# A change to a kernel

A Trainium2 kernel in Tile. Each change is traced through the code before it is run; then its result is given, and at the end why.

## The inputs

From the reference program:

~~~python
D_MODEL = 1024
BATCH = 1
SEQ = 128
DEPTH = 2
DEC_BATCH = 1
DEC_SEQ = 1024
PAST_LEN = 128
EPS = 1e-6
NEG_INF = -1e30
GRID_W = 64
N_A_LAYERS = (DEPTH + 1) // 2
N_C_LAYERS = DEPTH // 2
H_A = 4
DK_A = 128
DV_A = 128
A_KEY = H_A * DK_A
A_WIDTH = H_A * DV_A
HGRN_CHUNK = 32
H_B = 8
DH_B = 64
B_WIDTH = H_B * DH_B
NA_KH = 8
NA_KW = 16
NA_COL_BLOCK = 16
NA_BAND = NA_COL_BLOCK + NA_KW
NA_N_COL_BLOCKS = GRID_W // NA_COL_BLOCK
CTX_Q_BLOCK = 128
EVEN_SPLITS = (A_KEY, A_KEY, A_KEY, A_WIDTH, A_WIDTH, B_WIDTH, B_WIDTH, B_WIDTH, B_WIDTH)
EVEN_IN = 3 * A_KEY + 2 * A_WIDTH + 4 * B_WIDTH
W_C = 1024
H_C = 8
BW_C = W_C // H_C
CONV_W = 4
RG_C = 8.0
kernel_name = 'bidir_hgrn2_natten_rglru_prefix_dit_step'
~~~

The reference program's inputs, by name, type and shape:

~~~text
x_prompt: float32 [1, 128, 1024]
x_sample: float32 [1, 1024, 1024]
state_hgrn: float32 [1, 1, 2, 4, 128, 128]
cache_na_k: float32 [1, 1, 8, 128, 64]
cache_na_v: float32 [1, 1, 8, 128, 64]
state_rglru: float32 [1, 1, 2, 1024]
c: float32 [1, 1024]
c_ctx: float32 [1024]
norm_gain: float32 [2, 1024]
w_mod: float32 [2, 1024, 3072]
b_mod: float32 [2, 3072]
w_in_even: float32 [1, 1024, 4608]
w_out_even: float32 [1, 1024, 1024]
hgrn_lb_logits: float32 [2, 2, 512]
hgrn_out_gain: float32 [1, 4, 128]
na_rel_bias: float32 [1, 8, 15, 31]
w_in_odd: float32 [1, 1024, 2048]
w_out_odd: float32 [1, 1024, 1024]
conv_w: float32 [1, 4, 1024]
conv_b: float32 [1, 1024]
rg_gate_w: float32 [1, 2, 2, 8, 128, 128]
rg_gate_b: float32 [1, 2, 2, 1024]
rg_lambda: float32 [1, 2, 1024]
final_gain: float32 [1024]
~~~

## The kernel

This version passes the check below. Parts that the changes do not touch are left out, as marked.

~~~python
from contextlib import ExitStack
import concourse.bass as bass
import concourse.tile as tile
from concourse import mybir
from concourse._compat import with_exitstack
F32 = mybir.dt.float32
F32R = mybir.dt.float32r
BF = mybir.dt.bfloat16
I32 = mybir.dt.int32
AF = mybir.ActivationFunctionType
OP = mybir.AluOpType
AX = mybir.AxisListType
D = 1024
T = 1152
NCH = 3
CW = 384
EPS = 1e-6
SLAB = 1160
SM = {}
_o = 0
for _n, _w in (("cond", 16), ("ng", 16), ("logit", 16), ("ogain", 4), ("convw", 32), ("convb", 8),
               ("gateb", 32), ("lam", 16), ("s0", 16)):
    SM[_n] = (_o, _o + _w)
    _o += _w
NSM = _o
@with_exitstack
def trunk_kernel(ctx: ExitStack, tc: tile.TileContext, x, wm0, wm, bmr, wfe, wv, woe, wfo, woo, rgw, sm, st0,
                 kct, vcd, bias, msk, amask, cst, fg, y_out, ost, ok, ov, orl):
    nc = tc.nc
    const = ctx.enter_context(tc.tile_pool(name="const", bufs=1))
    mp = ctx.enter_context(tc.tile_pool(name="minis", bufs=72))
    sp = ctx.enter_context(tc.tile_pool(name="slabs", bufs=20))
    pp = ctx.enter_context(tc.tile_pool(name="psum", bufs=1, space=bass.MemoryType.PSUM))
    dp = ctx.enter_context(tc.tile_pool(name="scratch", bufs=1, space=bass.MemoryType.DRAM))
    V, A, G, PE = nc.vector, nc.scalar, nc.gpsimd, nc.tensor
    def mini(name, dt=F32):
        return mp.tile([128, CW], dt, name=name, tag="mini")
    def slab(name, shape=(128, T), dt=F32):
        return sp.tile(list(shape), dt, name=name, tag="slab")
    PB = {"mm": 3, "a": 2, "b": 2, "o": 1}
    def psum(tag, shape=(128, 512)):
        return pp.tile(list(shape), F32, name="ps_" + tag, tag=tag, bufs=PB[tag])
    def load(out, in_):
        return nc.sync.dma_start(out=out, in_=in_)
    def store(out, in_):
        return nc.sync.dma_start(out=out, in_=in_)
    chain = {"load": None, "set": None, "users": []}
    SETS = {AF.Sigmoid: (2,), AF.Exp: (6, 0), AF.Ln: (6,), AF.Tanh: (0,), AF.Sqrt: (3,)}
    def after(i, names):
        for n in names:
            tc.add_manual_dep(i, n, mybir.DependencyInfo(
                mybir.DependencyClass.NoSync, mybir.DependencyReason.DATA), reason="table order")
    def act(out, in_, func, **kw):
        if func in SETS and chain["set"] not in SETS[func]:
            ld = mybir.InstLoadActFuncSet(name=nc.get_next_instruction_name(), engine=nc.scalar.engine,
                                          act_func_set_id=SETS[func][0], ins=[], outs=[])
            nc.scalar.add_instruction(ld)
            after(ld, chain["users"])
            chain.update(load=ld.name, set=SETS[func][0], users=[])
        i = A.activation(out, in_, func, **kw)
        if func in SETS:
            after(i.ins, [chain["load"]])
            chain["users"].append(i.ins.name)
        return i
    smt = const.tile([128, NSM], F32, name="smt")
    load(smt, sm)
    cs = const.tile([128, 128], F32, name="cs")
    load(cs, cst)
    ident = cs
    am = const.tile([128, 256], I32, name="am")
    scm = const.tile([128, CW], BF, name="scm")
    epst = const.tile([128, 1], F32, name="epst")
    nhalf = const.tile([128, 1], F32, name="nhalf")
    vbc = const.tile([128, 512], F32, name="vbc")
    condS = const.tile([128, 8, 32], F32, name="condS")
    modA = [const.tile([128, 8, 2], F32, name=f"modA{l}") for l in range(2)]
    modB = [const.tile([128, 8, 2], F32, name=f"modB{l}") for l in range(2)]
    lbt = const.tile([128, 8], F32, name="lbt")
    oml = const.tile([128, 8], F32, name="oml")
    rgc = const.tile([128, 16], F32, name="rgc")
    nrgc = const.tile([128, 16], F32, name="nrgc")
    hgb = const.tile([128, 32], F32, name="hgb")
    rgfin = const.tile([128, 16], F32, name="rgfin")
    gate_d = dp.tile([2, 2, 1024], F32, name="gate_d")
    x1_d = dp.tile([9, 128, 1024], F32, name="x1_d")
    vb_d = dp.tile([8, 128, 512], F32, name="vb_d")
    def smc(n, i=None, j=None):
        a, b = SM[n]
        if i is None:
            return smt[:, a:b]
        return smt[:, a + i:a + (i + 1 if j is None else j)]
    V.memset(epst, EPS)
    V.memset(nhalf, -0.5)
    V.memset(scm, 1.0)
    V.memset(scm[:, 0:CW:64], 0.0)
    V.memset(condS, 0.0)
    csig = const.tile([128, 16], F32, name="csig")
    act(csig, smc("cond"), AF.Sigmoid)
    V.tensor_tensor(condS[:, :, 0:2], csig.rearrange("p (k c) -> p k c", c=2),
                    smc("cond").rearrange("p (k c) -> p k c", c=2), OP.mult)
    lg = smc("logit").rearrange("p (d w h) -> p d w h", d=2, w=2)
    t8 = [const.tile([128, 2, 4], F32, name=f"t8{i}") for i in range(3)]
    V.tensor_tensor(t8[0], lg[:, :, 0], lg[:, :, 1], OP.max)
    V.tensor_tensor(t8[1], lg[:, :, 0], t8[0], OP.subtract)
    V.tensor_tensor(t8[2], lg[:, :, 1], t8[0], OP.subtract)
    act(t8[1], t8[1], AF.Exp)
    act(t8[2], t8[2], AF.Exp)
    V.tensor_tensor(t8[0], t8[1], t8[2], OP.add)
    V.reciprocal(t8[0], t8[0])
    V.tensor_tensor(lbt.rearrange("p (d h) -> p d h", d=2), t8[1], t8[0], OP.mult)
    V.tensor_scalar(oml, lbt, -1.0, 1.0, OP.mult, OP.add)
    sp_t = [const.tile([128, 16], F32, name=f"sp{i}") for i in range(4)]
    lam = smc("lam")
    V.tensor_scalar(sp_t[0], lam, -1.0, None, OP.mult)
    V.tensor_tensor(sp_t[1], lam, sp_t[0], OP.max)
    act(sp_t[1], sp_t[1], AF.Exp, scale=-1.0)
    V.tensor_scalar(sp_t[2], sp_t[1], 2.0, None, OP.add)
    V.reciprocal(sp_t[2], sp_t[2])
    V.tensor_tensor(sp_t[1], sp_t[1], sp_t[2], OP.mult)
    V.tensor_tensor(sp_t[2], sp_t[1], sp_t[1], OP.mult)
    V.memset(sp_t[3], 1.0 / 17)
    for n in (15, 13, 11, 9, 7, 5, 3, 1):
        V.tensor_tensor(sp_t[3], sp_t[3], sp_t[2], OP.mult)
        V.tensor_scalar(sp_t[3], sp_t[3], 1.0 / n, None, OP.add)
    V.tensor_tensor(sp_t[3], sp_t[3], sp_t[1], OP.mult)
    V.tensor_scalar(sp_t[3], sp_t[3], 2.0, None, OP.mult)
    V.tensor_scalar(sp_t[0], sp_t[0], 0.0, None, OP.max)
    V.tensor_tensor(sp_t[3], sp_t[3], sp_t[0], OP.add)
    V.tensor_scalar(rgc, sp_t[3], 4.0, None, OP.mult)
    V.tensor_scalar(nrgc, sp_t[3], -4.0, None, OP.mult)
    V.tensor_scalar(hgb, smc("gateb"), 0.5, None, OP.mult)
    ORD1 = [0, 1, 2, 3]
    for j in range(4):
        ORD1 += [8 + j, 4 + j]
    ORD1 += [12, 13, 14, 15]
    wsrc = [wfe[i] for i in range(4)] + [wv[0, 0, 0], wv[0, 0, 1]] + [wfe[i] for i in range(4, 8)] \
        + [wv[0, 1, 0], wv[0, 1, 1]] \
        + [wfe[i] for i in range(8, 16)] + [wv[1, b, kh] for b in range(2) for kh in range(2)] \
        + [wfe[i] for i in range(16, 28)] + [woe[k] for k in range(8)] + [wfo[i] for i in ORD1] \
        + [woo[k] for k in range(8)]
    IVA = (4, 10)
    IH = (0, 6, 12, 16)
    IVB, IP, IWE, IFO, IWO = 20, 24, 36, 44, 60
    raw, split = {}, {}
    wstate = {"l": 0, "s": 0}
    def w_load(upto):
        while wstate["l"] <= min(upto, len(wsrc) - 1):
            i = wstate["l"]
            raw[i] = slab("wraw", (128, 1024))
            s = wsrc[i]
            load(raw[i], s.rearrange("p k n -> p (k n)") if len(s.shape) == 3 else s)
            wstate["l"] += 1
    def do_split(r, name, lo_eng=None):
        n = r.shape[1]
        hi, lo = slab(name + "h", (128, n), F32R), slab(name + "l", (128, n), F32R)
        act(hi, r, AF.Copy)
        (lo_eng or G).tensor_tensor(lo, r, hi.bitcast(F32), OP.subtract)
        return hi, lo
    def w_split(upto, lo_eng=None):
        w_load(upto)
        while wstate["s"] <= min(upto, len(wsrc) - 1):
            i = wstate["s"]
            split[i] = do_split(raw.pop(i), "w", lo_eng)
            wstate["s"] += 1
    def w_get(i, la_load, la_split):
        w_split(i)
        w_split(i + la_split)
        w_load(i + la_load)
        return split[i]
    rows = {}
    def mod_load(g, ks):
        for k in ks:
            for hf in range(2):
                t = slab("wm", (128, 1024))
                load(t, wm[g - 1, k, :, hf * 1024:(hf + 1) * 1024])
                rows[g, k, hf] = t
    def mod_row(g):
        t = slab("bmrow", (128, 512))
        ap = bass.AP(tensor=bmr.tensor, offset=bmr.offset + g * 2048, ap=[[512, 4], [0, 32], [1, 512]])
        load(t, ap)
        return t
    def mod_mm(g, ps, ks):
        for k in ks:
            for b in range(4):
                PE.matmul(ps[32 * b:32 * b + 32, :], condS[:, k, :],
                          rows[g, k, b // 2][:, (b % 2) * 512:(b % 2 + 1) * 512],
                          start=(k == 0), stop=(k == 7), skip_group_check=True)
    def mod_evac(g, ps, bm):
        R = slab("modR", (128, 512))
        V.tensor_tensor(R, ps, bm, OP.add)
        return R
    def mod_feat(R, tag):
        pt = psum(tag)
        for j in range(4):
            PE.transpose(pt[:, j * 128:(j + 1) * 128], R[:, j * 128:(j + 1) * 128], ident)
        return pt.rearrange("p (j g c) -> p g j c", j=4, c=32)
    def set_B(l, ptv, g0):
        V.tensor_copy(modB[l].rearrange("p (g j) c -> p g j c", g=2), ptv[:, g0:g0 + 2, :, 0:2])
    def set_A(l, ptv, g0):
        gn = smc("ng", 8 * l, 8 * l + 8).rearrange("p (g j) -> p g j", g=2)
        for g in range(2):
            V.scalar_tensor_tensor(modA[l].rearrange("p (g j) c -> p g j c", g=2)[:, g], ptv[:, g0 + g, :, 0:2],
                                   1.0, gn[:, g][:, :, None].to_broadcast([128, 4, 2]), op0=OP.add, op1=OP.mult)
    def gate_rows(l, R, g0):
        for b in range(2):
            store(gate_d[l, :, b * 512:(b + 1) * 512], R[32 * (g0 + b):32 * (g0 + b) + 2, :])
    hT = {}
    def stats(xt, junk, cuts=(0, D)):
        ss = const.tile([128, 6], F32, name="ss", bufs=4)
        for i, (p, q) in enumerate(zip(cuts, cuts[1:])):
            act(junk[:, p:q], xt[:, p:q], AF.Square, scale=1.0 / 32, accum_out=ss[:, i:i + 1])
            if i == 0:
                V.tensor_scalar(ss[:, 4:5], ss[:, 0:1], EPS, None, OP.add)
            else:
                V.tensor_tensor(ss[:, 4:5], ss[:, 4:5], ss[:, i:i + 1], OP.add)
        G.tensor_tensor(ss[:, 5:6], ss[:, 4:5], nhalf, OP.pow)
        return ss[:, 5:6]
    def norm_tile(xt, junk=None, cuts=(0, D)):
        rs = stats(xt, slab("junk", (128, 1024)) if junk is None else junk, cuts)
        out = []
        for a in (0, 384, 768):
            n = min(384, D - a)
            t = mini("xn")[:, 0:n]
            V.tensor_scalar(t, xt[:, a:a + n], rs, None, OP.mult)
            out.append(t)
        return out
    def to_hT(l, c, k, xn, tag, lo_eng=None):
        pt = psum(tag)
        for i in range(3):
            PE.transpose(pt[:, i * 128:(i + 1) * 128], xn[i][k // 3][:, (k % 3) * 128:(k % 3 + 1) * 128], ident)
        tmp = mini("htmp")
        segs = [(0, 128, 0), (128, CW, 1)] if c == 0 else [(0, CW, 1)]
        for a, b, cd in segs:
            V.tensor_scalar(tmp[:, a:b], pt[:, a:b], modA[l][:, k, cd:cd + 1], modB[l][:, k, cd:cd + 1],
                            OP.mult, OP.add)
        hi, lo = mini("hTh", F32R), mini("hTl", F32R)
        act(hi, tmp, AF.Copy)
        (lo_eng or G).tensor_tensor(lo, tmp, hi.bitcast(F32), OP.subtract)
        hT[k, c] = (hi, lo)
    def to_hT2(l, c, ks, xn, tag):
        pts = {}
        for k in ks:
            pts[k] = psum(tag)
            for i in range(3):
                PE.transpose(pts[k][:, i * 128:(i + 1) * 128], xn[i][k // 3][:, (k % 3) * 128:(k % 3 + 1) * 128],
                             ident)
        tmp = {k: mini("htmp") for k in ks}
        segs = [(0, 128, 0), (128, CW, 1)] if c == 0 else [(0, CW, 1)]
        for k in ks:
            for a, b, cd in segs:
                V.tensor_scalar(tmp[k][:, a:b], pts[k][:, a:b], modA[l][:, k, cd:cd + 1], modB[l][:, k, cd:cd + 1],
                                OP.mult, OP.add)
        for k in ks:
            hT[k, c] = (mini("hTh", F32R), mini("hTl", F32R))
            act(hT[k, c][0], tmp[k], AF.Copy)
        for k in ks:
            V.tensor_tensor(hT[k, c][1], tmp[k], hT[k, c][0].bitcast(F32), OP.subtract)
    ucount = [0]
    def mm_f(o, i, c, k):
        wh, wl = split[i]
        hh, hl = hT[k, c]
        w1, w2 = wh[:, k * 128:(k + 1) * 128], wl[:, k * 128:(k + 1) * 128]
        PE.matmul(o, w1, hh, start=(k == 0), stop=False)
        PE.matmul(o, w1, hl, start=False, stop=False)
        PE.matmul(o, w2, hh, start=False, stop=(k == 7))
    def unit_f(i, c, tag=None):
        ucount[0] += 1
        ps = psum(tag or ("o" if i >= IFO and ucount[0] % 4 == 0 else "mm"))
        o = ps[:, :CW]
        for k in range(8):
            mm_f(o, i, c, k)
        return o
    def unit_v(i, t):
        ps = psum("mm")
        o = ps[:, :256]
        c, tt = divmod(t, 3)
        for k in range(8):
            hh, hl = hT[k, c]
            hh, hl = hh[:, tt * 128:(tt + 1) * 128], hl[:, tt * 128:(tt + 1) * 128]
            wh, wl = split[i + k // 4]
            w1, w2 = wh[:, (k % 4) * 256:(k % 4 + 1) * 256], wl[:, (k % 4) * 256:(k % 4 + 1) * 256]
            PE.matmul(o, hh, w1, start=(k == 0), stop=False)
            PE.matmul(o, hh, w2, start=False, stop=False)
            PE.matmul(o, hl, w1, start=False, stop=(k == 7))
        return o
    agenda = {}
    clock = {"u": 0}
    def at(u, f, *a):
        agenda.setdefault(u, []).append((f, a))
    def tick():
        u = clock["u"]
        for f, a in agenda.pop(u, []):
            f(*a)
        clock["u"] = u + 1
    va = {}
    yT = {}
    HQ, HS, HK = {}, {}, {}
    def gate_evac(key, o, twice=False):
        t = mini("yT")
        if twice:
            act(t, o, AF.Tanh, scale=0.5)
            V.scalar_tensor_tensor(t, t, 1.0, o, op0=OP.add, op1=OP.mult)
        else:
            act(t, o, AF.Sigmoid)
            V.tensor_tensor(t, o, t, OP.mult)
        yT[key] = t
    def head_evac(h, n, c, o):
        if n == 0:
            HQ[h, c] = mini("q")
            act(HQ[h, c], o, AF.Copy)
        elif n < 3:
            if (h, n - 1) not in HS:
                HS[h, n - 1] = slab("s")
            act(HS[h, n - 1][:, c * CW:(c + 1) * CW], o, AF.Sigmoid)
            HK[h, n - 1, c] = mini("kp")
            act(HK[h, n - 1, c], o, AF.Sigmoid, scale=-1.0)
        else:
            gate_evac((h, c), o)
    bm0 = mod_row(0)
    xs = {}
    def x_load(ts):
        for t in ts:
            xs[t] = slab("xt", (128, 1024))
            load(xs[t], x[t])
    def mod0_load(jj):
        for kk in range(4):
            rows[jj, kk] = slab("wm", (128, 1024))
            load(rows[jj, kk], wm0[jj, :, kk * 1024:(kk + 1) * 1024])
# ... lines 329 to 333 left out
    xn0 = [norm_tile(xs.pop(t)) for t in range(3)]
    ng0 = smc("ng", 0, 8)
    acc0 = [psum(t) for t in ("mm", "mm", "mm", "o")]
    pieces = []
    for jj in range(4):
        pm = psum("a")
        for kk in range(4):
            for k in (2 * kk, 2 * kk + 1):
                for b in range(4):
                    PE.matmul(pm[32 * b:32 * b + 32, 0:128], condS[:, k, :],
                              rows[jj, kk][:, (k % 2) * 512 + b * 128:(k % 2) * 512 + (b + 1) * 128],
                              start=(k == 0), stop=(k == 7), skip_group_check=True)
            if kk < 3:
                for n, k in pieces[kk * len(pieces) // 3:(kk + 1) * len(pieces) // 3]:
                    mm_f(acc0[n][:, :CW], n, 0, k)
        R = mini("modR0")[:, 0:128]
        V.tensor_tensor(R, pm[:, 0:128], bm0[:, jj * 128:(jj + 1) * 128], OP.add)
        if jj < 2:
            w_split(jj + 1, V)
# ... lines 353 to 358 left out
        elif jj == 2:
            x_load(range(6, 9))
        pt = psum("a")
        PE.transpose(pt[:, 0:128], R, ident)
        ptv = pt[:, 0:128].rearrange("p (s k c) -> p s k c", s=2, k=2)
        kz = slice(2 * jj, 2 * jj + 2)
        V.tensor_copy(modB[0][:, kz, :], ptv[:, 0, :, 0:2])
        V.scalar_tensor_tensor(modA[0][:, kz, :], ptv[:, 1, :, 0:2], 1.0,
                               ng0[:, kz][:, :, None].to_broadcast([128, 2, 2]), op0=OP.add, op1=OP.mult)
        to_hT2(0, 0, (2 * jj, 2 * jj + 1), xn0, "b")
        if jj == 2:
# ... lines 370 to 379 left out
    head_evac(0, 2, 0, acc0[2][:, :CW])
    acc1 = [psum("mm"), psum("mm"), psum("mm")]
    for kk in range(4):
        to_hT2(0, 1, (2 * kk, 2 * kk + 1), xn1, "b")
# ... lines 384 to 408 left out
    HC, HA, HT, HP, HAT, HEX, HO = {}, {}, {}, {}, {}, {}, {}
    def ew1(h, d):
        i = d * 4 + h
        s = HS.pop((h, d))
        act(s, s, AF.Ln, scale=oml[:, i:i + 1], bias=lbt[:, i:i + 1])
# ... lines 414 to 418 left out
        anc = const.tile([128, 18], F32, name="anc", bufs=2)
        ex = const.tile([128, 28], F32, name="ex", bufs=4)
# ... lines 421 to 435 left out
    def ew1x(h, d):
        s, ex = HA[h, d], HEX[h, d]
        C = slab("eb")
        act(C, s, AF.Exp)
        act(s, s, AF.Exp, scale=-1.0)
        act(ex[:, 0:19], ex[:, 0:19], AF.Exp)
        HC[h, d] = C
# ... lines 443 to 463 left out
    def qt(h, d, c, r, n=128):
        if d == 0:
            return HC[h, 0][:, c * CW + r * n:c * CW + (r + 1) * n]
        return HQ[h, c][:, r * n:(r + 1) * n]
# ... lines 468 to 496 left out
    def ew3(h, d):
        a, ex, f = HA[h, d], HEX[h, d], d
        a3 = a.rearrange("p (t s) -> p t s", s=128)
        G.tensor_tensor(a3, a3, ex[:, 1 - f:18:2, None].to_broadcast([128, 9, 128]), OP.mult)
        for c in range(3):
            qv = HC[h, 0][:, c * CW:(c + 1) * CW] if d == 0 else HQ[h, c]
            q4 = qv.rearrange("p (t e s) -> p t e s", e=2, s=64)[:, :, 1 - f, :]
            V.tensor_tensor(q4, q4, ex[:, 6 * c + f:6 * c + 6:2, None].to_broadcast([128, 3, 64]), OP.mult)
    def ktrans(h, d):
        a = HA.pop((h, d))
        kt = slab("kt", (128, 9, 128))
        for t0, n in ((0, 4), (4, 4), (8, 1)):
            pb = psum("b")
            for t in range(n):
                PE.transpose(pb[:, t * 128:(t + 1) * 128], a[:, (t0 + t) * 128:(t0 + t + 1) * 128], ident)
            act(kt[:, t0:t0 + n, :].rearrange("p t d -> p (t d)"), pb[:, :n * 128], AF.Copy)
        HT[h, d] = kt
    def kv(h, d, gi):
        seq = [0] + (list(range(1, 8)) if d == 0 else list(range(8, 1, -1)))
        if gi == 0:
# ... lines 517 to 535 left out
    def o_chunk(h, c):
# ... lines 537 to 544 left out
        on, sq = mini("on"), mini("osq")
        ss = const.tile([128, 8], F32, name="oss", bufs=3)
# ... lines 547 to 554 left out
    def o_trans(h, c):
        on = HO.pop((h, c))
        pt = psum("a")
        for r in range(3):
            z = slice(r * 128, (r + 1) * 128)
            PE.transpose(pt[:, z], on[:, z], ident)
        V.scalar_tensor_tensor(yT[h, c], pt[:, :CW], smc("ogain", h), yT[h, c], op0=OP.mult, op1=OP.mult)
    def o_done(h, c):
        if c == 2:
            for d in range(2):
                HP.pop((h, d))
                HEX.pop((h, d))
            HC.pop((h, 0))
            HAT.pop((h, 0))
            va.pop(h)
            for cc in range(3):
                HQ.pop((h, cc))
    def s0_load(h):
        for d in range(2):
            S0[h, d] = mini("st0")[:, 0:128]
            load(S0[h, d], st0[:, d * 4 + h, :])
    STEP = [0, 1, 3, 4, 7, 9, 10, 11, 13, 15, 17, 20, 21, 21]
    def head(h, first=None):
        i0 = IH[h]
        U = clock["u"] + (15 if h == 0 else 12)
# ... lines 580 to 609 left out
    BS = (0, 8, 24, 32)
    def vb_unit(b, t):
        o = unit_v(IVB + 2 * b, t)
        if t == 0:
            dst = vbc[:, b * 256:(b + 1) * 256]
        else:
            if (t - 1) // 2 not in vbt:
                vbt[(t - 1) // 2] = slab("vbt", (128, 2, 512))
            dst = vbt[(t - 1) // 2][:, (t - 1) % 2, b * 256:(b + 1) * 256]
        with tc.high_priority(200):
            act(dst, o, AF.Copy)
        tick()
    def band_copy(Rg):
        src = vbt.pop(Rg)
        store(vb_d[2 * Rg:2 * Rg + 2].rearrange("t p f -> p t f"), src)
        v0 = vb_d[2 * Rg]
        for jp in range(2):
            t = slab("vband", (128, 2, 512))
            vband[Rg, jp] = t
            for jj in range(2):
                load(t[:, jj, :], bass.AP(tensor=v0.tensor, offset=v0.offset + BS[2 * jp + jj] * 512,
                                          ap=[[64 * 512, 4], [512, 32], [1, 512]]))
# ... lines 632 to 643 left out
    def mod_step(g, k):
        if k == 0:
            mst["ps"] = psum("a")
        mod_mm(g, mst["ps"], [k])
        rows.pop((g, k, 0))
        rows.pop((g, k, 1))
# ... lines 650 to 653 left out
        if k == 7:
            R = mod_evac(g, mst["ps"], mod_row(g))
# ... lines 656 to 662 left out
    def rows_of(c):
        out, o0, end = [], 128 if c == 0 else 0, CW
        while o0 < end:
            r = (c * CW + o0 - 128) // 64
            n = min(8 - r % 8, (end - o0) // 64)
            out.append((o0, r, n))
            o0 += n * 64
        return out
    def q_evac(dst, o, c):
        if c == 0:
            act(dst[:, 0:128], o[:, 0:128], AF.Copy, scale=-0.125)
        qv = dst[:, 128:T].rearrange("p (h j r c) -> p h r j c", h=2, j=4, r=8)
        for o0, r, n in rows_of(c):
            act(qv[:, r // 8, 8 - r % 8 - n:8 - r % 8][:, ::-1], o[:, o0:o0 + n * 64].rearrange("p (r j c) -> p r j c", r=n, j=4),
                         AF.Copy, scale=-0.125)
    kc_t, vc_t, mkt = [], [], []
    nbm = {}
    def cache_load():
        for p in range(4):
            t = mini("kc")[:, 0:128]
            load(t, kct[:, p, :])
            kc_t.append(t)
        for b in range(2):
            t = mini("vc")[:, 0:256]
            load(t, vcd[:, b * 256:(b + 1) * 256])
            vc_t.append(t)
    def mask_load():
        for v in range(6):
            t = mini("mkt")
            load(t, msk[v])
            mkt.append(t)
    def bias_load(p):
        for hf in range(2):
            for j in range(3):
                for h in (2 * p, 2 * p + 1):
                    t = mini("bT")
                    s0 = 4 if hf == 0 else 0
                    ap = bass.AP(tensor=bias.tensor, offset=bias.offset + h * 35328 + j * 736 + s0 * 32,
                                 ap=[[32, 8], [2208, 16], [1, 384]])
                    load(t, ap)
                    n = mini("nbm")
                    (V if p == 0 and h else G).tensor_tensor(n, mkt[hf * 3 + j], t, OP.subtract)
                    nbm[h, hf, j] = n
# ... lines 706 to 709 left out
    JT = (0, 1, 1, 2)
    aR, aP, aPT, aO = {}, {}, {}, {}
    def grid(apx, e):
        return apx[64 * e:64 * e + 64, 128:T].rearrange("p (r c) -> p r c", c=64)
    def a_score(i):
        p, hf, j = items[i]
        P = slab("P", (128, 2, 512))
        nm = const.tile([128, 8], F32, name="nm", bufs=3)
        if hf >= 0:
            S = [psum("mm"), psum("o" if i % 2 else "mm")]
            for e in range(2):
                o0 = 128 + hf * 512 + j * 128
                lq = aq[p][64 * e:64 * e + 64, o0:o0 + 128]
                rk = grid(ak[p], e)[:, 4 * hf:4 * hf + 12, BS[j]:BS[j] + 32]
                PE.matmul(S[e][:, 0:384], lq, rk, start=True, stop=True)
            for e in range(2):
                o0 = 128 + hf * 512 + j * 128
                PE.matmul(S[e][:, 384:512], aq[p][64 * e:64 * e + 64, o0:o0 + 128],
                          kc_t[p][64 * e:64 * e + 64, :], start=True, stop=True)
            for e in range(2):
                V.tensor_reduce(nm[:, 4 * e:4 * e + 1], S[e][:, 384:512], AX.X, OP.min)
                V.tensor_tensor_reduce(S[e][:, 0:384], S[e][:, 0:384], nbm[2 * p + e, hf, JT[j]], 1.0,
                                       nm[:, 4 * e:4 * e + 1], OP.add, OP.min, nm[:, 4 * e + 1:4 * e + 2])
                act(P[:, e, :], S[e], AF.Exp, scale=-1.0, bias=nm[:, 4 * e + 1:4 * e + 2],
                             accum_out=nm[:, 4 * e + 2:4 * e + 3])
                V.reciprocal(nm[:, 4 * e + 3:4 * e + 4], nm[:, 4 * e + 2:4 * e + 3])
                V.tensor_scalar(P[:, e, :], P[:, e, :], nm[:, 4 * e + 3:4 * e + 4], 0.5, OP.mult, OP.mult)
        else:
            S = [psum("mm"), psum("o" if i % 2 else "mm")]
            for e in range(2):
                PE.matmul(S[e][:, 0:128], aq[p][64 * e:64 * e + 64, 0:128],
                          ak[p][64 * e:64 * e + 64, 0:128], start=True, stop=True)
            for e in range(2):
                s_ = S[e][:, 0:128]
                V.tensor_reduce(nm[:, 4 * e + 1:4 * e + 2], s_, AX.X, OP.min)
                act(P[:, e, 0:128], s_, AF.Exp, scale=-1.0, bias=nm[:, 4 * e + 1:4 * e + 2],
                             accum_out=nm[:, 4 * e + 2:4 * e + 3])
                V.reciprocal(nm[:, 4 * e + 3:4 * e + 4], nm[:, 4 * e + 2:4 * e + 3])
# ... lines 748 to 751 left out
    def a_trans(i):
        p, hf, j = items[i]
        P = aP.pop(i)
        PT = slab("PT", (128, 2, 512))
        n = 4 if hf >= 0 else 1
        for e in range(2):
            pt = psum("a")
            for a in range(n):
                PE.transpose(pt[:, a * 128:(a + 1) * 128], P[:, e, a * 128:(a + 1) * 128], ident)
            act(PT[:, e, :n * 128], pt[:, :n * 128], AF.Copy)
        aPT[i] = PT
    def a_pv(i):
        p, hf, j = items[i]
        PT = aPT.pop(i)
        if hf >= 0:
            if j == 0:
                aO[p, hf] = psum("b")
            o = aO[p, hf][:, j * 128:(j + 1) * 128]
            for a in range(4):
                for e in range(2):
                    cc = slice((2 * p + e) * 64, (2 * p + e) * 64 + 64)
                    lv = vband[a + hf, j // 2][:, j % 2, cc] if a < 3 else vc_t[p // 2][:, ((2 * p + e) % 4) * 64:((2 * p + e) % 4) * 64 + 64]
                    PE.matmul(o[64 * e:64 * e + 64, :], lv, PT[:, e, a * 128:(a + 1) * 128], start=(a == 0),
                              stop=(a == 3), skip_group_check=True)
            if j == 3:
                ov4 = aO.pop((p, hf)).rearrange("p (j r c) -> p j r c", j=4, r=8)
                for c in range(3):
                    for o0, r, n in rows_of(c):
                        if r // 8 == hf:
                            yv = yT[4 + p, c][:, o0:o0 + n * 64].rearrange("p (r j c) -> p j r c", r=n, j=4)
                            V.tensor_tensor(yv, ov4[:, :, 8 - r % 8 - n:8 - r % 8, :][:, :, ::-1], yv, OP.mult)
        else:
            o = psum("b")
            for e in range(2):
                cc = slice((2 * p + e) * 64, (2 * p + e) * 64 + 64)
                PE.matmul(o[64 * e:64 * e + 64, 0:128], vbc[:, cc], PT[:, e, 0:128], start=True, stop=True,
                          skip_group_check=True)
            V.tensor_tensor(yT[4 + p, 0][:, 0:128], o[:, 0:128], yT[4 + p, 0][:, 0:128], OP.mult)
    U = clock["u"]
    at(U + 2, mod_load, 1, [0])
# ... lines 792 to 794 left out
    for p in range(4):
        for n in range(3):
            i = IP + 3 * p + n
            w_get(i, 0, 1 if i + 1 < IWE else 0)
            if n < 2:
                dst = slab("kq")
                (ak, aq)[n][p] = dst
            for c in range(3):
                o = unit_f(i, c, (None, "a", "b")[c] if p == 3 and n == 2 else None)
                tick()
                z = slice(c * CW, (c + 1) * CW)
                if n == 0:
                    act(dst[:, z], o, AF.Copy)
                elif n == 1:
                    q_evac(dst, o, c)
                else:
                    gate_evac((4 + p, c), o, True)
                    if p == 3:
                        for k in range(8):
# ... lines 814 to 818 left out
            if n == 0:
                store(ok[p], dst[:, 0:128])
            split.pop(i)
    while agenda:
# ... lines 823 to 839 left out
    def y_split(c, ks=range(8)):
        for k in ks:
            yv = yT.pop((k, c))
            hi, lo = mini("yh", F32R), mini("yl", F32R)
            act(hi, yv, AF.Copy)
            V.tensor_tensor(lo, yv, hi.bitcast(F32), OP.subtract)
            ysp[k, c] = (hi, lo)
    YS0, YS1, HT1 = (1, 3), (0, 3), (3, 7)
    HALVES = (0, 512, 1024)
    def out_tiles(i0, ts, last=8, cuts=HALVES):
        ps = {t: [psum("o" if n == 1 and p else "mm") for p in cuts[:-1]] for n, t in enumerate(ts)}
        for ks in (range(last), range(last, 8)):
            for t in ts:
                c, tt = divmod(t, 3)
                z = slice(tt * 128, (tt + 1) * 128)
                for o, p, q in zip(ps[t], cuts, cuts[1:]):
                    for k in ks:
                        yh, yl = ysp[k, c]
                        wh, wl = split[i0 + k]
                        PE.matmul(o[:, :q - p], yh[:, z], wh[:, p:q], start=(k == 0), stop=False)
                        PE.matmul(o[:, :q - p], yh[:, z], wl[:, p:q], start=False, stop=False)
                        PE.matmul(o[:, :q - p], yl[:, z], wh[:, p:q], start=False, stop=(k == 7))
        return ps
    def resid(ps, gt, xt, cuts=HALVES):
        r = slab("res", (128, 1024))
        for o, p, q in zip(ps, cuts, cuts[1:]):
            V.tensor_tensor(r[:, p:q], o[:, :q - p], gt[:, p:q], OP.mult)
            V.tensor_tensor(xt[:, p:q], xt[:, p:q], r[:, p:q], OP.add)
        return r
    def gate_tile(l, cd):
        t = slab("gate", (128, 1024))
        src = gate_d[l, cd]
        load(t, bass.AP(tensor=src.tensor, offset=src.offset, ap=[[0, 128], [1, 1024]]))
        return t
    gt = gate_tile(0, 0)
    w_split(IWE + 7, V)
    y_split(0)
    xn = {}
    for t in range(9):
        xt = slab("xt", (128, 1024))
        load(xt, x[t])
        ps = out_tiles(IWE, [t])[t]
        r = resid(ps, gt, xt)
        if t == 0:
            gt = gate_tile(0, 1)
        store(x1_d[t], xt)
        xn[t] = norm_tile(xt, r, HALVES)
        if t in YS0:
            y_split(1 + YS0.index(t))
        if t in HT1:
            c = HT1.index(t)
            for k in range(8):
                to_hT(1, c, k, [xn[3 * c + i] for i in range(3)], "b")
    for i in range(8):
        split.pop(IWE + i)
    gt = None
    gw = {}
    def gw_get(h):
        r = slab("gwr", (128, 512))
        load(r, rgw[h].rearrange("p g n -> p (g n)"))
        t = slab("gw", (128, 2, 512), F32R)
        hi, lo = t[:, 0], t[:, 1]
        act(hi, r, AF.Copy)
        G.tensor_tensor(lo, r, hi.bitcast(F32), OP.subtract)
        gw[h] = (hi, lo)
    XP, XC, XS, GR, GI, RH = {}, {}, {}, {}, {}, {}
    def xc_of(j, a, b):
        o = 0 if b <= 128 else 3
        return XC[j][:, a + o:b + o]
    def conv(j):
        xp = XP.pop(j)
        acc = slab("xc", (128, 1155))
        w = [smc("convw", 4 * j + i) for i in range(4)]
        V.tensor_scalar(acc, xp[:, 0:1155], w[0], smc("convb", j), OP.mult, OP.add)
        for i in (1, 2, 3):
            V.scalar_tensor_tensor(acc, xp[:, i:i + 1155], w[i], acc, op0=OP.mult, op1=OP.add)
        hi, lo = slab("xch", dt=F32R), slab("xcl", dt=F32R)
        XC[j], XS[j] = acc, (hi, lo)
        for a, b in ((0, 128), (128, T)):
            act(hi[:, a:b], xc_of(j, a, b), AF.Copy)
        for a, b in ((0, 128), (128, T)):
            V.tensor_tensor(lo[:, a:b], xc_of(j, a, b), hi[:, a:b].bitcast(F32), OP.subtract)
    def gates(j, d):
        hi, lo = XS[j]
        wh, wl = gw[j]
        GR[j, d] = slab("gr")
        dst = [mini("yT") for c in range(3)] if d == 0 or j < 6 else None
        if d == 0:
            for c in range(3):
                yT[j, c] = dst[c]
        else:
            if dst is None:
                gi = slab("gi")
                dst = [gi[:, c * CW:(c + 1) * CW] for c in range(3)]
            GI[j] = dst
        for c in range(3):
            z = slice(c * CW, (c + 1) * CW)
            for q in range(2):
                g = 2 * d + q
                ps = psum(("a", "b")[q])
                o = ps[:, :CW]
                n = slice(g * 128, (g + 1) * 128)
                PE.matmul(o, wh[:, n], hi[:, z], start=True, stop=False)
                PE.matmul(o, wh[:, n], lo[:, z], start=False, stop=False)
                PE.matmul(o, wl[:, n], hi[:, z], start=False, stop=True)
                i = (d * 2 + q) * 8 + j
                act(GR[j, d][:, z] if q == 0 else dst[c], o, AF.Tanh, scale=0.5, bias=hgb[:, i:i + 1])
        if d == 1:
            XS.pop(j)
            gw.pop(j)
    RT = {}
    def rg_exp(j, d):
        r = GR[j, d]
        t = RT[j, d] = slab("rt")
        ci = slice(d * 8 + j, d * 8 + j + 1)
        act(t, r, AF.Tanh, scale=rgc[:, ci], bias=rgc[:, ci])
        act(r, r, AF.Exp, scale=nrgc[:, ci], bias=nrgc[:, ci])
        t2 = slab("ra")
        if d:
            act(t2, r, AF.Square)
        else:
            G.tensor_tensor(t2, r, r, OP.mult)
        V.scalar_tensor_tensor(t, t2, 1.0, t, op0=OP.add, op1=OP.mult)
    def rg_sqrt(j, d):
        act(RT[j, d], RT[j, d], AF.Sqrt, scale=0.25)
    def rg_scan(j, d):
        a, r = GR.pop((j, d)), RT.pop((j, d))
        ci = d * 8 + j
        s0c = smc("s0", ci)
        us = [yT[j, c] for c in range(3)] if d == 0 else GI.pop(j)
        segs = ((0, 0, 128), (0, 128, CW), (1, CW, 2 * CW), (2, 2 * CW, T))
        for c, x0, x1 in segs:
            u = us[c][:, x0 - c * CW:x1 - c * CW]
            V.scalar_tensor_tensor(u, u, 1.0, xc_of(j, x0, x1), op0=OP.add, op1=OP.mult)
        for c in range(3):
            G.tensor_tensor(us[c], us[c], r[:, c * CW:(c + 1) * CW], OP.mult)
        prev = {0: 0.0, 128: s0c} if d == 0 else {128: 0.0, T: s0c}
        for c, x0, x1 in segs[::-1] if d else segs:
            u, av = us[c][:, x0 - c * CW:x1 - c * CW], a[:, x0:x1]
            st = prev.get(x1 if d else x0)
            if st is None:
                st = us[c + 1][:, 0:1] if d else us[c - 1][:, CW - 1:CW]
            if d:
                u, av = u[:, ::-1], av[:, ::-1]
            V.tensor_tensor_scan(u, av, u, st, OP.mult, OP.add)
        V.tensor_copy(rgfin[:, ci:ci + 1], us[0][:, 0:1] if d else us[0][:, 127:128])
        if d:
            XC.pop(j)
            for c in range(3):
                V.tensor_tensor(yT[j, c], yT[j, c], us[c], OP.add)
    POS1 = {n: IFO + i for i, n in enumerate(ORD1)}
    def xb_unit(j, c):
        if j not in XP:
            XP[j] = slab("xp", (128, SLAB))
            V.memset(XP[j][:, 0:2], 0.0)
            V.memset(XP[j][:, 130:133], 0.0)
            V.memset(XP[j][:, 1157:1158], 0.0)
        w_get(POS1[j], 3, 3)
        o = unit_f(POS1[j], c)
        if c == 0:
            act(XP[j][:, 2:130], o[:, 0:128], AF.Copy)
            act(XP[j][:, 133:389], o[:, 128:CW], AF.Copy)
        else:
            act(XP[j][:, 5 + c * CW:5 + (c + 1) * CW], o, AF.Copy)
        if c == 2:
            split.pop(POS1[j])
    SG = {}
    def g_unit(j, c):
        w_get(POS1[8 + j], 3, 3)
        if j not in SG:
            SG[j] = slab("sg")
        o = unit_f(POS1[8 + j], c)
        sg = SG[j][:, c * CW:(c + 1) * CW]
        act(sg, o, AF.Tanh, scale=0.5)
        V.scalar_tensor_tensor(sg, sg, 1.0, o, op0=OP.add, op1=OP.mult)
        if c == 2:
            split.pop(POS1[8 + j])
    def y_fin(j):
        for c in range(3):
            V.scalar_tensor_tensor(yT[j, c], yT[j, c], 0.5, SG[j][:, c * CW:(c + 1) * CW], op0=OP.mult, op1=OP.mult)
        SG.pop(j)
    def rg_front(j):
        gates(j, 0)
        gates(j, 1)
        for d in range(2):
            rg_exp(j, d)
    def rg_root(j):
        for d in range(2):
            rg_sqrt(j, d)
    def rg_back(j):
        for d in range(2):
            rg_scan(j, d)
    def conv_all(j):
        gw_get(j)
        conv(j)
    PF = [8, 12, 17, 24, 27, 32, 38, 44]
    PC = [3, 4, 3, 14, 19, 26, 26, 37]
    PK = [18, 16, 18, 32, 50, 37, 55, 56]
    PS = [11, 17, 22, 26, 32, 38, 42, 51]
    PY = [29, 25, 37, 38, 34, 42, 50, 57]
    WP = [45, 44, 51, 47]
    seq = [(n, c) for n in ORD1 for c in range(3)]
    ends = {n: i + 1 for i, (n, c) in enumerate(seq)}
    ev = {}
    for j in range(8):
        for p, f in ((max(ends[j], PC[j]), conv_all), (PF[j], rg_front), (PS[j], rg_root), (max(PK[j], PS[j]), rg_back),
                     (max(PK[j] + 1, PS[j] + 1, ends[8 + j], PY[j]), y_fin)):
            ev.setdefault(p, []).append((f, j))
    for j, c in ((0, 0), (0, 1), (1, 0), (1, 1)):
        xb_unit(j, c)
    for k in range(8):
        to_hT(1, 2, k, [xn[6 + i] for i in range(3)], "b")
    xn.clear()
    for pos in range(max(ev) + 1):
        for f, j in ev.pop(pos, []):
            f(j)
        if pos in WP:
            w_split(IWO + 3 + WP.index(pos), V)
        if pos >= 48:
            continue
        n, c = seq[pos]
        if n < 8:
            if n >= 2 or c == 2:
                xb_unit(n, c)
        else:
            g_unit(n - 8, c)
    store(orl, rgfin)
    hT.clear()
    w_split(IWO + 7, V)
    y_split(0, range(8))
    pst = out_tiles(IWO, (0, 1), 6)
    gt = gate_tile(1, 0)
    fgt = slab("fg", (128, 1024))
    load(fgt, bass.AP(tensor=fg.tensor, offset=fg.offset, ap=[[0, 128], [1, 1024]]))
    for t in range(9):
        xt = slab("xt", (128, 1024))
        load(xt, x1_d[t])
        cuts = HALVES if t < 8 else (0, 512, 768, 1024)
        ps = pst[t] if t < 2 else out_tiles(IWO, [t], 8, cuts)[t]
        r = resid(ps, gt, xt, cuts)
        if t == 0:
            gt = gate_tile(1, 1)
        rs = stats(xt, r, cuts)
        if t < 8:
            for p, q in ((0, 512), (512, 1024)):
                V.scalar_tensor_tensor(xt[:, p:q], xt[:, p:q], rs, fgt[:, p:q], op0=OP.mult, op1=OP.mult)
                store(y_out[t, :, p:q], xt[:, p:q])
        else:
            f = slab("xt", (128, 1024))
            for p, q in zip(cuts, cuts[1:]):
                V.tensor_tensor(f[:, p:q], xt[:, p:q], fgt[:, p:q], OP.mult)
            V.tensor_scalar(f[:, 512:], f[:, 512:], rs, None, OP.mult)
            act(f[:, :512], f[:, :512], AF.Copy, scale=rs)
            for p, q in ((512, 1024), (0, 512)):
                store(y_out[t, :, p:q], f[:, p:q])
        if t in YS1:
            y_split(1 + YS1.index(t))
_OUTS = [((9, 128, 1024), "float32"), ((128, 8, 128), "float32"), ((4, 128, 128), "float32"),
         ((128, 512), "float32"), ((128, 16), "float32")]
def _lay_out(i):
    import numpy as np
    def fm(a):
        n = a.shape[-1] // 128
        a = a.reshape(a.shape[:-1] + (n, 128))
        return np.moveaxis(a, -1, 0)
# ... lines 1105 to 1115 left out
    def blocks(w, n):
        return w.reshape(8, 128, n, 128).transpose(2, 1, 0, 3)
# ... lines 1118 to 1130 left out
    sm = {
# ... lines 1132 to 1135 left out
        "convw": fm(i["conv_w"][0]).transpose(0, 2, 1).reshape(128, 32),
        "convb": fm(i["conv_b"][0]),
        "gateb": fm(i["rg_gate_b"][0]).reshape(128, 32),
        "lam": fm(i["rg_lambda"][0]).reshape(128, 16),
# ... lines 1140 to 1146 left out
    S = np.zeros((8, 16, 3, 23, 32), np.float32)
    for c in range(16):
        for j, off in enumerate((15, 7, -1)):
            lo, hi = max(0, c - off), min(32, c - off + 31)
            S[:, c, j, 4:19, lo:hi] = rb[:, :, lo - c + off:hi - c + off]
    o["bias"] = S
    r, c = np.arange(7, -1, -1)[:, None, None, None], np.arange(16)[None, :, None, None]
    kr, kc = np.arange(12)[None, None, :, None], np.arange(32)[None, None, None, :]
# ... lines 1155 to 1167 left out
_INS = ["x", "wm0", "wm", "bmr", "wfe", "wv", "woe", "wfo", "woo", "rgw", "sm", "st0", "kct", "vcd", "bias", "msk", "amask",
        "cst", "fg"]
def kernel(**inputs):
    import numpy as np
    import concourse.bacc as _bacc
    import concourse.tile as _tile
    from concourse import mybir as _mybir
    from concourse.bass_utils import run_bass_kernel_spmd as _run
    laid = _lay_out({k: np.asarray(v) for k, v in inputs.items()})
    nc = _bacc.Bacc("TRN2", target_bir_lowering=False, num_devices=1)
    arrays, args = {}, []
    for n in _INS:
        a = np.ascontiguousarray(laid[n])
        arrays[f"in_{n}_dram"] = a
        args.append(nc.dram_tensor(f"in_{n}_dram", a.shape, _mybir.dt.from_np(a.dtype), kind="ExternalInput").ap())
    for k, (shape, dtype) in enumerate(_OUTS):
        args.append(nc.dram_tensor(f"out_{k}_dram", shape, _mybir.dt.from_np(np.dtype(dtype)),
# ... lines 1185 to 1195 left out
~~~

## The check

Each version is built for the chip and then run in the instruction-level simulator with its race detector on. The run must end, and the outputs must be finite and agree with the reference within bounds. A version can fail by a data race, a semaphore race, a deadlock, NaN or inf, wrong values, a read of memory that it has not written, or a refusal by the build. The simulator fills memory that was never written with NaN and refuses most reads of bytes that still belong to an earlier tile. Tile gives a tile its slot at its first write; tiles of one tag take their slots in the order in which the code first writes them, while other ready work may be reordered; a deadlock over slots is found when the kernel is built.

## Change 1, to the kernel above

~~~diff
--- before.py
+++ after.py
@@ -1,4 +1,5 @@
 from contextlib import ExitStack
+from functools import partial
 import concourse.bass as bass
 import concourse.tile as tile
 from concourse import mybir
@@ -126,7 +127,7 @@
     V.tensor_scalar(sp_t[3], sp_t[3], 2.0, None, OP.mult)
     V.tensor_scalar(sp_t[0], sp_t[0], 0.0, None, OP.max)
     V.tensor_tensor(sp_t[3], sp_t[3], sp_t[0], OP.add)
-    V.tensor_scalar(rgc, sp_t[3], 4.0, None, OP.mult)
+    V.tensor_scalar(rgc, sp_t[3], 2.0, None, OP.mult)
     V.tensor_scalar(nrgc, sp_t[3], -4.0, None, OP.mult)
     V.tensor_scalar(hgb, smc("gateb"), 0.5, None, OP.mult)
     ORD1 = [0, 1, 2, 3]
@@ -910,7 +911,7 @@
         xp = XP.pop(j)
         acc = slab("xc", (128, 1155))
         w = [smc("convw", 4 * j + i) for i in range(4)]
-        V.tensor_scalar(acc, xp[:, 0:1155], w[0], smc("convb", j), OP.mult, OP.add)
+        act(acc, xp[:, 0:1155], AF.Identity, scale=w[0], bias=smc("convb", j))
         for i in (1, 2, 3):
             V.scalar_tensor_tensor(acc, xp[:, i:i + 1155], w[i], acc, op0=OP.mult, op1=OP.add)
         hi, lo = slab("xch", dt=F32R), slab("xcl", dt=F32R)
@@ -919,34 +920,42 @@
             act(hi[:, a:b], xc_of(j, a, b), AF.Copy)
         for a, b in ((0, 128), (128, T)):
             V.tensor_tensor(lo[:, a:b], xc_of(j, a, b), hi[:, a:b].bitcast(F32), OP.subtract)
-    def gates(j, d):
+    GD = {}
+    GROUPS = [(d, c, q) for d in range(2) for c in range(3) for q in range(2)]
+    def gates(j, part):
         hi, lo = XS[j]
         wh, wl = gw[j]
-        GR[j, d] = slab("gr")
-        dst = [mini("yT") for c in range(3)] if d == 0 or j < 6 else None
-        if d == 0:
-            for c in range(3):
-                yT[j, c] = dst[c]
-        else:
-            if dst is None:
-                gi = slab("gi")
-                dst = [gi[:, c * CW:(c + 1) * CW] for c in range(3)]
-            GI[j] = dst
-        for c in range(3):
+        for d, c, q in GROUPS[3 * part:3 * part + 3]:
+            if (j, d) not in GR:
+                GR[j, d] = slab("gr")
+                dst = [mini("yT") for _ in range(3)] if d == 0 or j < 6 else None
+                if d == 0:
+                    for cc in range(3):
+                        yT[j, cc] = dst[cc]
+                else:
+                    if dst is None:
+                        gi = slab("gi")
+                        dst = [gi[:, cc * CW:(cc + 1) * CW] for cc in range(3)]
+                    GI[j] = dst
+                GD[j, d] = dst
             z = slice(c * CW, (c + 1) * CW)
-            for q in range(2):
-                g = 2 * d + q
-                ps = psum(("a", "b")[q])
-                o = ps[:, :CW]
-                n = slice(g * 128, (g + 1) * 128)
-                PE.matmul(o, wh[:, n], hi[:, z], start=True, stop=False)
-                PE.matmul(o, wh[:, n], lo[:, z], start=False, stop=False)
-                PE.matmul(o, wl[:, n], hi[:, z], start=False, stop=True)
-                i = (d * 2 + q) * 8 + j
-                act(GR[j, d][:, z] if q == 0 else dst[c], o, AF.Tanh, scale=0.5, bias=hgb[:, i:i + 1])
-        if d == 1:
+            g = 2 * d + q
+            ps = psum(("a", "b")[q])
+            o = ps[:, :CW]
+            n = slice(g * 128, (g + 1) * 128)
+            PE.matmul(o, wh[:, n], hi[:, z], start=True, stop=False)
+            PE.matmul(o, wh[:, n], lo[:, z], start=False, stop=False)
+            PE.matmul(o, wl[:, n], hi[:, z], start=False, stop=True)
+            i = (d * 2 + q) * 8 + j
+            act(GR[j, d][:, z] if q == 0 else GD[j, d][c], o, AF.Tanh, scale=0.5, bias=hgb[:, i:i + 1])
+        if part == 1:
+            GD.pop((j, 0))
+            rg_exp(j, 0)
+        if part == 3:
+            GD.pop((j, 1))
             XS.pop(j)
             gw.pop(j)
+            rg_exp(j, 1)
     RT = {}
     def rg_exp(j, d):
         r = GR[j, d]
@@ -954,14 +963,9 @@
         ci = slice(d * 8 + j, d * 8 + j + 1)
         act(t, r, AF.Tanh, scale=rgc[:, ci], bias=rgc[:, ci])
         act(r, r, AF.Exp, scale=nrgc[:, ci], bias=nrgc[:, ci])
-        t2 = slab("ra")
-        if d:
-            act(t2, r, AF.Square)
-        else:
-            G.tensor_tensor(t2, r, r, OP.mult)
-        V.scalar_tensor_tensor(t, t2, 1.0, t, op0=OP.add, op1=OP.mult)
     def rg_sqrt(j, d):
         act(RT[j, d], RT[j, d], AF.Sqrt, scale=0.25)
+        V.scalar_tensor_tensor(RT[j, d], GR[j, d], 1.0, RT[j, d], op0=OP.add, op1=OP.mult)
     def rg_scan(j, d):
         a, r = GR.pop((j, d)), RT.pop((j, d))
         ci = d * 8 + j
@@ -1018,11 +1022,6 @@
         for c in range(3):
             V.scalar_tensor_tensor(yT[j, c], yT[j, c], 0.5, SG[j][:, c * CW:(c + 1) * CW], op0=OP.mult, op1=OP.mult)
         SG.pop(j)
-    def rg_front(j):
-        gates(j, 0)
-        gates(j, 1)
-        for d in range(2):
-            rg_exp(j, d)
     def rg_root(j):
         for d in range(2):
             rg_sqrt(j, d)
@@ -1042,7 +1041,8 @@
     ends = {n: i + 1 for i, (n, c) in enumerate(seq)}
     ev = {}
     for j in range(8):
-        for p, f in ((max(ends[j], PC[j]), conv_all), (PF[j], rg_front), (PS[j], rg_root), (max(PK[j], PS[j]), rg_back),
+        for p, f in ((max(ends[j], PC[j]), conv_all), *[(PF[j] - 3 + n, partial(gates, part=n)) for n in range(4)],
+                     (PS[j], rg_root), (max(PK[j], PS[j]), rg_back),
                      (max(PK[j] + 1, PS[j] + 1, ends[8 + j], PY[j]), y_fin)):
             ev.setdefault(p, []).append((f, j))
     for j, c in ((0, 0), (0, 1), (1, 0), (1, 1)):
~~~

### Trace

**Step 1. The hunks.**
- `partial` is imported.
- `rgc` goes from factor 4.0 to 2.0 ([128,16] const tile).
- `conv`: the first tap moves from VectorE to `act(..., AF.Identity, scale=w[0], bias=...)`; `acc` and `xp` are slabs.
- `gates(j, d)` becomes `gates(j, part)`, three of twelve groups per part. It touches slabs `gr`, `gi`, `rt`, minis `yT`, and PSUM tags `a`, `b`. `rg_exp` is called after parts 1 and 3.
- `rg_exp` loses slab `ra` and its product; `rg_sqrt` gains a VectorE product reading `GR`.
- `rg_front` goes; the event table places parts at `PF[j]-3` to `PF[j]`.

**Step 2. Is the algebra kept?** Put x = 4·sp·(1+r) and a = exp(-x). Before: tanh(x)·(1+a²) = 1-a², and the root with scale 0.25 gives 0.5·sqrt(1-a²). Now t = tanh(x/2) = (1-a)/(1+a), and `rg_sqrt` forms 0.5·sqrt(t)·(1+a) = 0.5·sqrt((1-a)(1+a)). `GR` holds a by then, because `act(r, r, AF.Exp, ...)` ran in place. The two are equal.

**Step 3. Is the Identity tap legal?** The read is `xp[:, 0:1155]`. Columns 0:2, 130:133 and 1157:1158 come from memsets, the rest (2:130, 133:1157) from `xb_unit`, so all bytes are written. Per-partition scale and bias are allowed on ScalarE, and the Trainium skill's ScalarE page lists identity as filler in every table set, so staying outside `SETS` is harmless. Closed.

**Step 4. Does each part find its operands?** `ends` for j=0..7 is 3,6,9,12,18,24,30,36, so `conv_all` falls at 3,6,9,14,19,26,30,37. Part 0 falls at 5,9,14,21,24,29,35,41, always later. Parts 0 and 1 cover all six d=0 groups before `rg_exp(j, 0)`; part 3 ends d=1 before `XS.pop`. `PS` (11,17,22,26,32,38,42,51) follows `PF` everywhere. Names and contents are right.

**Step 5. Are the minis enough (72)?** hT holds 48. At position 31 `GI[5]` comes to 48+18 (yT 0..5)+3 (GI 3)+3 (GI 4)+3 = 75. GI 3 is freed by `rg_back(3)`, whose root is at 26 and which writes no new tile, so it may run ahead. At 35 yT 6 likewise takes the slots of GI 4, whose root is at 32. At 41 yT 7 gives 72. Closed by the roots lying earlier than each need.

**Step 6. What orders the roots?** `act` does `after(ld, chain["users"])` at each table switch, so a Sqrt load follows every Tanh and Exp written before it. Formerly `rg_front(5)` stood at 32, after `rg_root(4)` in that position's list, because j=4 is appended first. Now gates(5,0), (5,1), (5,2) stand at 29, 30, 31, in front of `rg_root(4)`. The Sqrt load of j=4 therefore waits for the Tanh writes into `GR[5,0]` and `GR[5,1]`, and for the Exp of `rg_exp(5, 0)`. Question: can these all get slabs while j=4 still holds its own?

**Step 7. Earlier windows, 20 slabs.** j=1, position 10, at `RT[1,0]`: weights 3..6 hold 8, j=0 at most 5, j=1 5, j=2 4, XP 3 1, plus the new one = 24. Weight 3's unit can finish. Weight 4's three matmul groups can sit in three `mm`/`o` tiles unevacuated. That frees 4, leaving 20, and it fits.

j=2, position 16, at `GR[2,1]`: 8+5+7+4+1 = 25; two weights freed likewise gives 21. The count of 5 for j=1 was too high: XC 1 is read in `rg_scan` only by the `(u+1)*xc` products, which need no root, so it can go early. That leaves 20. Fits.

j=3, position 21: 6+4+5+4 = 19. Fits.

**Step 8. Window of j=5, position 30.** Events first: `gates(5, 1)`, with `RT[5,0]`, then `conv_all(6)`. Then the unit is n=11 (`g_unit(3, 0)`), order index 10. It calls `w_get(POS1[11], 3, 3)`, which loads raw of index 13 and splits it to hi and lo. `SG[3]` is first written only after that. The slabs when lo of 13 is to be first written:
- weights 11 and 12: 4. Index 10 is counted as freed, its three groups parked in PSUM.
- j=4: GR and RT for both directions, 4. XC 4 is counted as freed.
- j=5: XC, xch, xcl, gw, `GR[5,0]`, `RT[5,0]`: 6.
- j=6: XC, xch, xcl, gw: 4.
- raw 13 and hi 13: 2.

That is 20; lo 13 is the 21st, and raw 13 cannot go until lo has read it.

**Step 9. Can any of the twenty be freed?**
- j=4's four: `rg_scan(4)` needs `rg_sqrt(4)`, whose load waits for the Tanh into `GR[5,1]` (position 31) and into `SG[3]`. Both slabs come after lo 13 in the tag's order.
- Weight 11: its unit needs three PSUM tiles. `PB` gives `mm` 3 and `o` 1. Index 10 occupies three, and its evacuation is the Tanh into `SG[3]`, behind lo 13. One tile is left, so index 11 cannot finish, nor can 12.
- j=5: part 3 still reads xch, xcl and gw. Its `a` group queues behind two `a` tiles that wait for `GR[5,1]`, and its Tanhs come after the Sqrt load. XC 5 waits for all of `GI[5]`, which part 3 completes. `GR[5,0]` and `RT[5,0]` need root 5 at position 38.
- j=6: its gates begin at 35, on new slabs.

Older slabs do not add to the total: SG 2 and j=3's can all be finished, so the count already favours the kernel. Nothing can be released; the cycle is lo 13 → j=4's slabs → Sqrt load → Tanh into `GR[5,1]` → slab behind lo 13.

**Step 10. Did the former order escape?** There j=5 held 4 at position 30, so lo 13 was the 19th, and `rg_root(4)` did not wait on gates of j=5. The count agrees with the passing version.

**Step 11. Weighing.** Arithmetic, operands and minis hold. The slab cycle follows from the fixed first-write order and the table-order edges, with a margin of one slot even after every early release is granted. The left-out parts do not touch this phase's slabs. The forecast is a deadlock over slots, found when the kernel is built, before any value can be compared.

Verdict before the run: it deadlocks (chance of passing: 10 in 100).

### Result

The version deadlocked.

~~~text
DeadlockException: Deadlock detected!
Tile ps_o_9860 (needed by I-9861, InstMatmult from kernel.py::264) is waiting for a slot of tag 'o' of pool 'psum' (bufs=1); all of that tag's slots are held by ps_o_9672.
Tile ps_a_9783 (needed by I-9784, InstMatmult from kernel.py::946) is waiting for a slot of tag 'a' of pool 'psum' (bufs=2); all of that tag's slots are held by ps_a_9703, ps_a_9713.
Tile ps_b_9895 (needed by I-9896, InstMatmult from kernel.py::946) is waiting for a slot of tag 'b' of pool 'psum' (bufs=2); all of that tag's slots are held by ps_b_9777, ps_b_9788.
Tile ps_mm_9905 (needed by I-9906, InstMatmult from kernel.py::264) is waiting for a slot of tag 'mm' of pool 'psum' (bufs=3); all of that tag's slots are held by ps_mm_9718, ps_mm_9796, ps_mm_9833.
Tile wl_9668 (needed by I-9670, InstTensorTensor from kernel.py::158) is waiting for a slot of tag 'slab' of pool 'slabs' (bufs=20); all of that tag's slots are held by gr_9333, gr_9439, gr_9586, gw_9461, gw_9651, rt_9404, rt_9517, rt_9646, wh_9354, wh_9526, wh_9667, wl_9355, wl_9527, wraw_9665, xc_9464, xc_9654, xch_9469, xch_9659, xcl_9470, xcl_9660.
If the tiles on a line above must be live at the same time, raise bufs= for their tag or give some of them another tag.
  line 1186, in kernel: with _tile.TileContext(nc) as tc:
~~~

## Trying a fix

Steps 8 and 9 found it: `wl_9668` is lo 13, blocked by the listed twenty, where `gr_9333`, `rt_9404`, `gr_9439` and `rt_9517` are j=4's four. `rg_root(4)` needs a place before `gates(5, 0)` at 29. Roots 0 to 3, 5 and 6 also follow later gates, so they move too.

~~~diff
--- before.py
+++ after.py
@@ -1035,5 +1035,5 @@
     PC = [3, 4, 3, 14, 19, 26, 26, 37]
     PK = [18, 16, 18, 32, 50, 37, 55, 56]
-    PS = [11, 17, 22, 26, 32, 38, 42, 51]
+    PS = [9, 14, 21, 24, 29, 35, 41, 51]
     PY = [29, 25, 37, 38, 34, 42, 50, 57]
     WP = [45, 44, 51, 47]
~~~

Each root now stands after its own part 3 and before part 0 of the next j; where positions coincide, the lower j is appended first. At lo 13 the count falls from 21 to 17. The tightest recount is position 15, where lo 8 gives 9 + 1 + 6 + 4 = 20, just fitting. Position 37 reaches 21, but weight 12 can be released through `SG[4]`. Minis stay within 72. Values keep the algebra of step 2. The remaining risk is a miscounted slot. Chance of passing: 83 in 100.

The patched version passed the check.

The pass confirms that the deadlock is gone; the version was not run on a chip. The patch cures the fault and keeps `gates` in four parts. "before `gates(5, 0)` at 29" asks too much: by the count, before `gates(5, 1)` at 30 would do, as `GR[5,0]` already has its slab and the Tanh into `SG[3]` is written later; this was not run. Position 6 also counts 20. The other six moves were not tested alone.

## Why change 1 failed

The rule comes from the code: before a `Sqrt` table load, `after(ld, chain["users"])` makes it wait for every earlier-written user of the current set. A root is therefore safe only where those users have slabs that can be granted before its own are given back. In the passing kernel `rg_front(5)` stood at 32, after `rg_root(4)`, since j=4 is appended first, so j=5 held four slabs at position 30.

On a chip. The build stops while the instructions are being ordered, so no program exists and nothing reaches a chip.

The trace in hindsight. The forecast was right. Steps 6, 8 and 9 decided it: the table-order edge from `GR[5,1]` to the root of j=4, then twenty holders with the low half of weight 13 as the 21st. The message also bears out the parked units of step 9, in PSUM tags `mm` and `o`. Step 7 left the window of j=4, positions 24 to 26, uncounted; none of the message's waiting tiles is first written there. The patched version moves the roots and leaves the parts of `gates` at their positions. The left-out lines were not needed.

To carry over. When work is split into earlier schedule positions in a kernel that orders table loads by manual edges, check which later load now waits on it. Then count the slots held at each first write of that tag, up to the last tile that the load's wait needs.
